# A change to a kernel

A Trainium2 kernel in Tile. Each change is traced through the code before it is run; then its result is given, and at the end why.

## The inputs

From the reference program:

~~~python
D_MODEL = 1024
BATCH = 1
SEQ = 1024
DEPTH = 1
GLA_HEADS = 4
GLA_DV = D_MODEL // GLA_HEADS
GLA_DK = GLA_DV // 2
GLA_RANK = 16
GLA_TAU = 16.0
GLA_CHUNK = 64
SWA_HD = 64
SWA_HEADS = D_MODEL // SWA_HD
SWA_KV_HEADS = 2
SWA_WINDOW = 128
ROPE_DIM = SWA_HD // 4
ROPE_THETA = 500000.0
D_FF = 2816
CONV_W = 3
N_BRANCH = 2
LN_EPS = 1e-5
RMS_EPS = 1e-6
ALPHA = (2.0 * DEPTH) ** 0.25
BETA = (8.0 * DEPTH) ** -0.25
N_MOD = 6
SPLITS = (
    GLA_HEADS * GLA_DK,
    GLA_HEADS * GLA_DK,
    GLA_HEADS * GLA_DV,
    GLA_HEADS * GLA_DV,
    GLA_RANK,
    SWA_HEADS * SWA_HD,
    SWA_KV_HEADS * SWA_HD,
    SWA_KV_HEADS * SWA_HD,
    N_BRANCH * D_MODEL,
)
D_IN = sum(SPLITS)
SPLIT_POINTS = tuple(int(v) for v in np.cumsum(SPLITS)[:-1])
kernel_name = "hybrid_gla_swa_convffn_deepnorm_adaln"
_first_inputs = setup_inputs
_narrow_inputs = setup_inputs
~~~

The reference program's inputs, by name, type and shape:

~~~text
x: float32 [1, 1024, 1024]
c: float32 [1, 1024]
positions: int32 [1, 1024]
w_ada: float32 [1, 1024, 6144]
b_ada: float32 [1, 6144]
w_in: float32 [1, 1024, 6416]
gla_w_lr: float32 [1, 16, 512]
gla_b_lr: float32 [1, 512]
gla_norm_g: float32 [1, 256]
swa_sinks: float32 [1, 16]
w_o: float32 [1, 1024, 1024]
ln1_g: float32 [1, 1024]
ln1_b: float32 [1, 1024]
w_up: float32 [1, 1024, 5632]
conv_w: float32 [1, 3, 5632]
conv_b: float32 [1, 5632]
w_down: float32 [1, 2816, 1024]
ln2_g: float32 [1, 1024]
ln2_b: float32 [1, 1024]
~~~

## The kernel

This version passes the check below.

~~~python
import heapq
from contextlib import ExitStack
import numpy as np
import concourse.bass as bass
import concourse.tile as tile
from concourse import mybir
from concourse._compat import with_exitstack
F32 = mybir.dt.float32
F32R = mybir.dt.float32r
F16 = mybir.dt.float16
BF16 = mybir.dt.bfloat16
I32 = mybir.dt.int32
AF = mybir.ActivationFunctionType
ALU = mybir.AluOpType
PSUM = bass.MemoryType.PSUM
P = 128
S = 1024
D = 1024
NT = S // P
NK = D // P
DFF = 2816
NFF = DFF // P
GH = 4
DK = 128
ALPHA = 2.0 ** 0.25
LN_EPS = 1e-5
RMS_EPS = 1e-6
PSCALE = 2.0 ** 14
KV_SPLIT = (2, 2, 2, 2)
N_LAST = 3
def _constants():
    t = np.arange(P)[:, None]
    i = np.arange(P)[None, :]
    ch = (t // 64) == (i // 64)
    mid = (i // 64) * 64 + 31
    e1 = (ch & (t <= i)).astype(np.float32) - (ch & (t <= mid)).astype(np.float32)
    e3 = (t <= i).astype(np.float32)
    eye = np.eye(P, dtype=np.float32)
    cst = np.concatenate([e1, e3, eye], axis=1).astype(np.float32)
    half = 8
    inv = np.power(np.float32(500000.0), -(np.arange(0, 16, 2, dtype=np.float32) / np.float32(16.0)),
                   dtype=np.float32)
    return cst, np.ascontiguousarray(np.broadcast_to(inv[None, :], (P, half)))
def _pieces(w, kt_per, cols):
    return w.reshape(NK // kt_per, kt_per, P, cols).transpose(0, 2, 1, 3).reshape(-1, P, kt_per * cols)
def _layout(a):
    w_in = a["w_in"][0]
    qa, ka, va, ra, lra, qb, kb, vb, gates = np.split(
        w_in, np.cumsum([512, 512, 1024, 1024, 16, 1024, 128, 128])[:8], axis=1)
    ga, gb = gates[:, :D], gates[:, D:]
    kv = np.concatenate([kb, vb, lra], axis=1).reshape(NK, P, 272).transpose(1, 0, 2)
    wkv = np.ascontiguousarray(kv)
    big = []
    cols = lambda w, g: w[:, 256 * g:256 * g + 256]
    for g in range(4):
        big.append(_pieces(cols(gb, g), 2, 256))
        big.append(_pieces(cols(qb, g), 2, 256))
    for h in range(GH):
        ks = slice(128 * h, 128 * h + 128)
        big.append(_pieces(cols(ra, h), 2, 256))
        big.append(_pieces(np.concatenate([qa[:, ks], ka[:, ks]], axis=1), 2, 256))
        big.append(_pieces(cols(ga, h), 2, 256))
        big.append(_pieces(cols(va, h), 2, 256))
    w_o = a["w_o"][0]
    big.append(_pieces(w_o[:, 0:256], 2, 256))
    big.append(_pieces(w_o[:, 256:512], 2, 256))
    big.append(_pieces(w_o[:, 512:1024], 1, 512))
    w_up = a["w_up"][0]
    for i in range(NFF):
        sl = slice(P * i, P * i + P)
        big.append(_pieces(np.concatenate([w_up[:, sl], w_up[:, DFF + P * i:DFF + P * i + P]], axis=1), 2, 256))
    wbig = np.concatenate(big, axis=0)
    wdn = a["w_down"][0].reshape(NFF, P, 2, 512).transpose(0, 2, 1, 3)
    wa = a["w_ada"][0]
    ada1 = np.concatenate([wa[:, 0:D].reshape(NK, P, NK, P), wa[:, D:2 * D].reshape(NK, P, NK, P)], axis=3)
    ada1 = ada1.reshape(2, 4, P, NK, 256).transpose(3, 0, 2, 1, 4).reshape(2 * NK, P, 1024)
    ada2 = wa[:, 2 * D:].reshape(NK, P, 4, D).transpose(2, 0, 1, 3).reshape(4 * NK, P, D)
    cst, inv = _constants()
    cw = a["conv_w"][0].reshape(3, 2 * NFF, P).transpose(2, 1, 0).reshape(P, 6 * NFF)
    cb = a["conv_b"][0].reshape(2 * NFF, P).T
    col = lambda v: v.reshape(-1, P).T
    ba = a["b_ada"][0]
    pv = np.concatenate([col(a["c"][0]), col(ba[0:D]), col(ba[D:2 * D]), col(ba[3 * D:4 * D]), col(ba[4 * D:5 * D]),
                         cw, cb], axis=1)
    bc = lambda v: np.broadcast_to(v[None, :], (P, v.shape[0]))
    sm = np.concatenate([bc(a["swa_sinks"][0]), inv, bc(a["gla_norm_g"][0])], axis=1)
    lr = np.concatenate([a["gla_w_lr"][0], a["gla_b_lr"]], axis=0)
    rows = np.stack([bc(ba[2 * D:3 * D]), bc(ba[5 * D:6 * D]), bc(a["ln1_g"][0]), bc(a["ln1_b"][0]),
                     bc(a["ln2_g"][0]), bc(a["ln2_b"][0])])
    pos = a["positions"].reshape(NT, P).T
    return dict(x=a["x"][0], pos=pos, wkv=wkv, wbig=wbig, wdn=wdn, ada1=ada1, ada2=ada2, cst=cst, pv=pv, sm=sm,
                lr=lr, rows=rows)
_NAMES = ["x", "pos", "wkv", "wbig", "wdn", "ada1", "ada2", "cst", "pv", "sm", "lr", "rows"]
@with_exitstack
def hybrid_layer_kernel(ctx: ExitStack, tc: tile.TileContext, x, pos, wkv, wbig, wdn, ada1, ada2, cst, pv, sm, lr,
                        rows, out):
    nc = tc.nc
    act, dve, pool, pe, sp = nc.scalar, nc.vector, nc.gpsimd, nc.tensor, nc.sync
    ctx.enter_context(tc.manual_schedule(engines={mybir.EngineType.PE}))
    cp = ctx.enter_context(tc.tile_pool(name="cp", bufs=1))
    hp = ctx.enter_context(tc.tile_pool(name="hp", bufs=4))
    yp = ctx.enter_context(tc.tile_pool(name="yp", bufs=8))
    wp = ctx.enter_context(tc.tile_pool(name="wp", bufs=8))
    sq = ctx.enter_context(tc.tile_pool(name="sq", bufs=3))
    ps = ctx.enter_context(tc.tile_pool(name="ps", bufs=2, space=PSUM))
    def ps1(name="pj"):
        return ps.tile([P, 512], F32, name=name, tag=name)
    def ps2():
        return ps.tile([P, 1024], F32, name="w2", tag="w2")
    ident = cp.tile([P, P], F32, name="ident")
    pv_sb = cp.tile([P, 40 + 8 * NFF], F32, name="pv_sb")
    sm_sb = cp.tile([P, 16 + 8 + 256], F32, name="sm_sb")
    pos_sb = cp.tile([P, NT], I32, name="pos_sb")
    sp.dma_start(pv_sb, pv)
    sp.dma_start(ident, cst[:, 256:384])
    sp.dma_start(pos_sb, pos)
    sp.dma_start(sm_sb, sm)
    ccum = cp.tile([P, 256], F32R, name="ccum")
    identr = cp.tile([P, P], F32R, name="identr")
    act.copy(out=identr, in_=ident)
    sinks = sm_sb[:, 0:16]
    invf = sm_sb[:, 16:24]
    gn4 = sm_sb[:, 24:280]
    act.mul(out=gn4, in_=gn4, mul=0.25)
    ones = cp.tile([P, P], F32, name="ones")
    pool.memset(ones, 1.0)
    mhalf = cp.tile([P, 1], F32, name="mhalf")
    pool.memset(mhalf, -0.5)
    ring = cp.tile([P, P], F32, name="ring")
    pool.memset(ring, 1.0)
    pool.affine_select(out=ring, in_=ring, pattern=[[-1, P]], compare_op=ALU.is_ge, fill=0.0, base=0,
                       channel_multiplier=1)
    diag = cp.tile([P, P], F32, name="diag")
    pool.memset(diag, 1.0)
    pool.affine_select(out=diag, in_=diag, pattern=[[1, P]], compare_op=ALU.is_ge, fill=0.0, base=0,
                       channel_multiplier=-1)
    pool.memset(diag[0:64, 64:128], 0.0)
    ring_m = ring.bitcast(I32).unsqueeze(1).to_broadcast([P, 4, P])
    diag_m = diag.bitcast(I32)
    a_sb = []
    for i in range(2):
        t_ = cp.tile([P, P], F32, name=f"a_sb{i}")
        pool.memset(t_, 0.0)
        a_sb.append(t_)
    mods = cp.tile([P, 4, NK], F32, name="mods")
    gate = cp.tile([P, D], F32, name="gate")
    csil = cp.tile([P, NK], F32, name="csil")
    ct = cp.tile([P, NK], F32, name="ct")
    act.activation(out=ct, in_=pv_sb[:, 0:8], func=AF.Tanh, scale=0.5)
    dve.scalar_tensor_tensor(out=csil, in0=ct, scalar=1.0, in1=pv_sb[:, 0:8], op0=ALU.add, op1=ALU.mult)
    dve.tensor_scalar(out=csil, in0=csil, scalar1=0.5, scalar2=None, op0=ALU.mult)
    cos2 = cp.tile([P, NT, 2, 8], F32, name="cos2")
    sin2 = cp.tile([P, NT, 2, 8], F32, name="sin2")
    def rope_tables(tp):
        posf = tp.tile([P, NT], F32, name="posf", bufs=1)
        dve.tensor_copy(posf, pos_sb)
        ang = tp.tile([P, NT, 8], F32, name="ang", bufs=1)
        for t in range(NT):
            dve.tensor_scalar(out=ang[:, t], in0=invf, scalar1=posf[:, t:t + 1], scalar2=None, op0=ALU.mult)
        magic = 12582912.0
        n = tp.tile([P, NT, 8], F32, name="rn", bufs=1)
        dve.tensor_scalar(out=n, in0=ang, scalar1=float(np.float32(1.0 / (2.0 * np.pi))), scalar2=magic, op0=ALU.mult,
                          op1=ALU.add)
        dve.tensor_scalar(out=n, in0=n, scalar1=-magic, scalar2=None, op0=ALU.add)
        rem = 2.0 * np.pi
        r = ang
        for bits in (8, 11, 11, 24):
            if bits == 24:
                c_ = float(np.float32(rem))
            else:
                e = np.floor(np.log2(abs(rem)))
                q = 2.0 ** (e - bits + 1)
                c_ = float(np.round(rem / q) * q)
            rem -= c_
            dve.scalar_tensor_tensor(out=r, in0=n, scalar=-c_, in1=r, op0=ALU.mult, op1=ALU.add)
        pi_f = 3.1415925
        dve.tensor_scalar(out=r, in0=r, scalar1=pi_f, scalar2=-pi_f, op0=ALU.min, op1=ALU.max)
        act.activation(out=sin2[:, :, 1, :], in_=r, func=AF.Sin)
        rc_ = tp.tile([P, NT, 8], F32, name="rcos", bufs=1)
        dve.scalar_tensor_tensor(out=rc_, in0=r, scalar=-1.0, in1=r, op0=ALU.mult, op1=ALU.max)
        dve.tensor_scalar(out=rc_, in0=rc_, scalar1=-1.0, scalar2=float(np.float32(np.pi / 2)), op0=ALU.mult,
                          op1=ALU.add)
        act.activation(out=cos2[:, :, 0, :], in_=rc_, func=AF.Sin)
        dve.tensor_copy(cos2[:, :, 1, :], cos2[:, :, 0, :])
        dve.tensor_scalar(out=sin2[:, :, 0, :], in0=sin2[:, :, 1, :], scalar1=-1.0, scalar2=None, op0=ALU.mult)
    class Stream:
        def __init__(self):
            self.items = []
            self.tiles = []
        def add(self, src, shape, fold=None, wd=False):
            self.items.append((src, shape, fold, wd))
            return len(self.items) - 1
        def emit_to(self, n):
            while len(self.tiles) <= min(n, len(self.items) - 1):
                src, shape, fold, wd = self.items[len(self.tiles)]
                k, c = shape
                st = wp.tile([P, k, c], F32, name="wst", tag="wst", bufs=4)
                if wd:
                    hi, lo = (wd_pool[0].tile([P, k, c], F32R, name="wd" + hl, tag="wd" + hl, bufs=2) for hl in "hl")
                else:
                    hi, lo = (wp.tile([P, k, c], F32R, name=n_, tag=n_) for n_ in ("whi", "wlo"))
                sp.dma_start(st, src.rearrange("p (k c) -> p k c", k=k))
                lo_eng = pool
                if fold is not None:
                    v, sl = fold
                    assert v in gate_done, v
                    (dve if v == 0 else pool).tensor_tensor(
                        out=st, in0=st, in1=gate[:, sl].unsqueeze(1).to_broadcast([P, k, c]), op=ALU.mult)
                    if v == 0 and c == 512 and len(self.tiles) % 2:
                        lo_eng = dve
                act.copy(out=hi, in_=st)
                lo_eng.tensor_tensor(out=lo, in0=st, in1=hi.bitcast(F32), op=ALU.subtract)
                self.tiles.append((hi, lo))
        def get(self, n, ahead=4):
            self.emit_to(n + ahead)
            return self.tiles[n]
    gate_done = set()
    wd_pool = []
    ws = Stream()
    wi = 0
    kv_ids = []
    k0 = 0
    for k in KV_SPLIT:
        kv_ids.append(ws.add(wkv[:, k0:k0 + k, :].rearrange("p k c -> p (k c)"), (k, 272)))
        k0 += k
    def add_group(fold=None, shape=(2, 256), n=4):
        nonlocal wi
        ids = []
        for _ in range(n):
            ids.append(ws.add(wbig[wi], shape, fold))
            wi += 1
        return ids
    g_gb, g_qb = [], []
    for g in range(4):
        g_gb.append(add_group())
        g_qb.append(add_group())
    g_r, g_ga, g_qk, g_v = [], [], [], []
    for h in range(GH):
        g_r.append(add_group())
        g_qk.append(add_group())
        g_ga.append(add_group())
        g_v.append(add_group())
    g_o = [add_group(fold=(0, slice(0, 256))), add_group(fold=(0, slice(256, 512))),
           add_group(fold=(0, slice(512, 1024)), shape=(1, 512), n=8)]
    dn_early = range(0, NFF - N_LAST)
    up_id, dn_id = {}, {}
    def add_down(i, wd):
        dn_id[i] = [ws.add(wdn[i, hf], (1, 512), (3, slice(512 * hf, 512 * hf + 512)), wd) for hf in range(2)]
    for i in range(NFF):
        up_id[i] = add_group()
        if i - 1 in dn_early:
            add_down(i - 1, True)
    for i in range(NFF - N_LAST, NFF):
        add_down(i, i == NFF - N_LAST)
    def kslice(ids, kt):
        base = 0
        for w_ in ids:
            n = ws.items[w_][1][0]
            if kt < base + n:
                hi, lo = ws.tiles[w_]
                return hi[:, kt - base, :], lo[:, kt - base, :]
            base += n
        raise IndexError
    now = [0.0]
    queue = []
    serial = [0]
    def at(delay, cost, fn, base=None):
        serial[0] += 1
        heapq.heappush(queue, ((now[0] if base is None else base) + delay, serial[0], cost, fn))
    def run_due():
        while queue and queue[0][0] <= now[0]:
            _, _, cost, fn = heapq.heappop(queue)
            now[0] += cost
            fn()
    def unit(mm, cost, evac):
        for kt in range(NK):
            mm(kt)
            now[0] += cost
            if kt < NK - 1:
                run_due()
        evac()
        run_due()
    def new_halves(name):
        return [[hp.tile([P, 4, NK, P], F32R, name=f"{name}{hl}", tag="h") for hl in "hl"] for _ in range(2)]
    def tm_mm(hT, t, ids, acc, kt):
        ah, al = hT[t // 4]
        wh, wl = kslice(ids, kt)
        lh, ll = ah[:, t % 4, kt, :], al[:, t % 4, kt, :]
        pe.matmul(acc, lhsT=lh, rhs=wh, start=(kt == 0), stop=False)
        pe.matmul(acc, lhsT=lh, rhs=wl, start=False, stop=False)
        pe.matmul(acc, lhsT=ll, rhs=wh, start=False, stop=(kt == NK - 1))
    def tm_unit(hT, t, ids, acc, evac):
        unit(lambda kt: tm_mm(hT, t, ids, acc, kt), 3 * acc.shape[-1] * 4.25e-4, evac)
    def ch_unit(hT, hf, ids, cs, acc, evac):
        ah, al = hT[hf]
        def mm(kt):
            wh, wl = kslice(ids, kt)
            wh, wl = wh[:, cs], wl[:, cs]
            pe.matmul(acc, lhsT=wh, rhs=ah[:, :, kt, :], start=(kt == 0), stop=False)
            pe.matmul(acc, lhsT=wh, rhs=al[:, :, kt, :], start=False, stop=False)
            pe.matmul(acc, lhsT=wl, rhs=ah[:, :, kt, :], start=False, stop=(kt == NK - 1))
        unit(mm, 0.65, evac)
    def norm_scalars(mv, eps):
        rs = sq.tile([P, 1], F32, name="rs")
        nb = sq.tile([P, 1], F32, name="nb")
        pool.tensor_scalar(out=rs, in0=mv[:, 1:2], scalar1=eps, scalar2=None, op0=ALU.add)
        pool.tensor_tensor(out=rs, in0=rs, in1=mhalf, op=ALU.pow)
        dve.scalar_tensor_tensor(out=nb, in0=mv[:, 0:1], scalar=-1.0, in1=rs, op0=ALU.mult, op1=ALU.mult)
        return rs, nb
    def ln_scalars(src):
        st = sq.tile([P, 2, 6], F32, name="bst")
        for i in range(2):
            dve.bn_stats(out=st[:, i], in_=src[:, 512 * i:512 * i + 512])
        mv = sq.tile([P, 2], F32, name="mv")
        dve.bn_aggr(out=mv, in_=st.rearrange("p a b -> p (a b)"))
        return norm_scalars(mv, LN_EPS)
    def to_half(hT, hf, kt, xns, sc, sh, tp, tp_ps, lo_eng, xb):
        for t in range(4):
            pe.transpose(out=tp_ps[:, t * P:(t + 1) * P], in_=xns[t][:, kt * P:(kt + 1) * P], identity=ident)
        hi, lo = hT[hf][0][:, :, kt, :], hT[hf][1][:, :, kt, :]
        hf32 = tp.tile([P, 4, P], F32, name="xt", tag="xt", bufs=xb)
        act.activation(out=hf32, in_=tp_ps.rearrange("p (a b) -> p a b", a=4), func=AF.Identity,
                       scale=sc[:, kt:kt + 1], bias=sh[:, kt:kt + 1])
        dve.tensor_copy(hi, hf32)
        lo_eng.tensor_tensor(out=lo, in0=hf32, in1=hi.bitcast(F32), op=ALU.subtract)
    def col_sum(acc, n, dst, b, pt):
        for j in range(n):
            pe.matmul(pt[:, 2 * j:2 * j + 2], lhsT=acc[:, j * P:(j + 1) * P], rhs=ones[:, 0:2], start=True, stop=True)
        dve.tensor_tensor(out=dst, in0=pt[:, 0:2 * n].rearrange("p (n two) -> p n two", two=2)[:, :, 0], in1=b,
                          op=ALU.add)
    y = [None] * NT
    lrT = cp.tile([17, S], F32, name="lrT")
    pool.memset(lrT, 1.0)
    hT = new_halves("h")
    s3ctx = ExitStack()
    s3a = s3ctx.enter_context(tc.tile_pool(name="s3a", bufs=1, side="right"))
    kst = [[s3a.tile([P, S], F32R, name=f"k{hl}{kv}", bufs=1) for hl in "hl"] for kv in range(2)]
    v3 = [s3a.tile([P, 2, 3, 64], BF16, name=f"v3_{t}", bufs=1) for t in range(NT)]
    def rope(q, nh, t, s3):
        ta = s3.tile([P, 4, 16], F32, name="ta")
        tb = s3.tile([P, 4, 2, 8], F32, name="tb")
        c_b = cos2[:, t].rearrange("p a b -> p (a b)").unsqueeze(1).to_broadcast([P, nh, 16])
        dve.tensor_tensor(out=ta[:, 0:nh], in0=q[:, :, 0:16], in1=c_b, op=ALU.mult)
        dve.tensor_tensor(out=tb[:, 0:nh, 0, :], in0=q[:, :, 8:16],
                          in1=sin2[:, t, 0, :].unsqueeze(1).to_broadcast([P, nh, 8]), op=ALU.mult)
        dve.tensor_tensor(out=tb[:, 0:nh, 1, :], in0=q[:, :, 0:8],
                          in1=sin2[:, t, 1, :].unsqueeze(1).to_broadcast([P, nh, 8]), op=ALU.mult)
        dve.tensor_tensor(out=q[:, :, 0:16], in0=ta[:, 0:nh], in1=tb[:, 0:nh].rearrange("p h a b -> p h (a b)"),
                          op=ALU.add)
    def kv_evac(t, acc):
        kf = s1.tile([P, 2, 64], F32, name="kf", tag="kf", bufs=3)
        act.copy(out=kf.rearrange("p a b -> p (a b)"), in_=acc[:, 0:128])
        lf = s1.tile([P, 16], F32, name="lf", bufs=4)
        act.copy(out=lf, in_=acc[:, 256:272])
        vf = s1.tile([P, 128], F32, name="vf", tag="on")
        act.copy(out=vf, in_=acc[:, 128:256])
        vv = vf.rearrange("p (a b) -> p a b", a=2)
        act.copy(out=v3[t][:, :, 0, :], in_=vv)
        dve.tensor_tensor(out=vv, in0=vv, in1=v3[t][:, :, 0, :], op=ALU.subtract)
        act.copy(out=v3[t][:, :, 1, :], in_=vv)
        dve.tensor_tensor(out=v3[t][:, :, 2, :], in0=vv, in1=v3[t][:, :, 1, :], op=ALU.subtract)
        rope(kf, 2, t, s1)
        kd = s1.tile([P, 2, 2, 2, 64], F32R, name="kd", bufs=2)
        for rep in range(2):
            act.copy(out=kd[:, 0, :, rep, :], in_=kf)
            dve.tensor_tensor(out=kd[:, 1, :, rep, :], in0=kf, in1=kd[:, 0, :, 0, :].bitcast(F32), op=ALU.subtract)
        def tr():
            w2 = ps2()
            kt_ps, lt_ps = w2[:, 0:512], w2[:, 512:1024]
            for hl in range(2):
                for kv in range(2):
                    i = 2 * hl + kv
                    pe.transpose(out=kt_ps.bitcast(F32R)[:, i * P:(i + 1) * P],
                                 in_=kd[:, hl, kv].rearrange("p a b -> p (a b)"), identity=identr)
            for hl in range(2):
                for kv in range(2):
                    i = 2 * hl + kv
                    act.copy(out=kst[kv][hl][:, t * P:(t + 1) * P], in_=kt_ps[:, i * P:(i + 1) * P])
            pe.transpose(out=lt_ps[0:16, 0:P], in_=lf, identity=ident)
            act.copy(out=lrT[0:16, t * P:(t + 1) * P], in_=lt_ps[0:16, 0:P])
        return tr
    s1ctx = ExitStack()
    s1 = s1ctx.enter_context(tc.tile_pool(name="s1", bufs=2))
    s3 = None
    if True:
        xn = []
        for t in range(NT):
            x_sb = yp.tile([P, D], F32, name="y")
            sp.dma_start(x_sb, x[t * P:(t + 1) * P, :])
            xn.append(x_sb)
        cc = s1.tile([P, 256], F32, name="aw", tag="aw", bufs=4)
        sp.dma_start(cc, cst[:, 0:256])
        act.copy(out=ccum, in_=cc)
        ws.emit_to(0)
        for t in range(NT):
            rs, nb = ln_scalars(xn[t])
            act.activation(out=xn[t], in_=xn[t], func=AF.Identity, scale=rs, bias=nb)
        rope_tables(s1)
        tr_ps = ps2()
        kv_ps = ps2()
        kv_acc = [ps1("pj"), ps1("pj"), ps1("m"), ps1("m"), kv_ps[:, 0:512]]
        for cch in range(NK):
            acc = s1.tile([P, 256], F32, name="acc1")
            for piece in range(4):
                aw = s1.tile([P, 2, 256], F32, name="aw", tag="aw", bufs=4)
                sp.dma_start(aw, ada1[2 * cch + piece // 2, :, (piece % 2) * 512:(piece % 2) * 512 + 512]
                             .rearrange("p (k c) -> p k c", k=2))
                for k in range(2):
                    kt = 2 * piece + k
                    if kt == 0:
                        dve.tensor_scalar(out=acc, in0=aw[:, k], scalar1=csil[:, kt:kt + 1], scalar2=None, op0=ALU.mult)
                    else:
                        dve.scalar_tensor_tensor(out=acc, in0=aw[:, k], scalar=csil[:, kt:kt + 1], in1=acc,
                                                 op0=ALU.mult, op1=ALU.add)
            if cch in (0, 2, 4):
                ws.emit_to(1 + cch // 2)
            pt = kv_ps[:, 512 + 4 * cch:516 + 4 * cch]
            col_sum(acc, 1, mods[:, 0, cch:cch + 1], pv_sb[:, 8 + cch:9 + cch], pt)
            col_sum(acc[:, 128:256], 1, mods[:, 1, cch:cch + 1], pv_sb[:, 16 + cch:17 + cch], pt[:, 2:4])
            dve.tensor_scalar(out=mods[:, 1, cch:cch + 1], in0=mods[:, 1, cch:cch + 1], scalar1=1.0, scalar2=None,
                              op0=ALU.add)
            for hf in range(2):
                to_half(hT, hf, cch, xn[4 * hf:4 * hf + 4], mods[:, 1], mods[:, 0], s1,
                        tr_ps[:, 512 * hf:512 * hf + 512], pool, 2)
            for t in range(5):
                tm_mm(hT, t, kv_ids, kv_acc[t][:, 0:272], cch)
        early = [4, 0, 1, 2, 3]
        kv_tr = {n: kv_evac(early[n], kv_acc[early[n]]) for n in range(2)}
        def late(n):
            kv_tr[n]()
            if n < 3:
                kv_tr[n + 2] = kv_evac(early[n + 2], kv_acc[early[n + 2]])
        for n in range(5):
            at(1.2 + 1.5 * n, 0.35, lambda n=n: late(n))
    for t in range(5, NT):
        acc = ps1()
        ws.get(kv_ids[-1])
        tm_unit(hT, t, kv_ids, acc[:, 0:272], lambda: at(3.0, 0.35, kv_evac(t, acc)))
    def ada_part(v, kt):
        for hf in range(2):
            cs = slice(512 * hf, 512 * hf + 512)
            aw = wp.tile([P, 512], F32, name="aw2", tag="wst", bufs=4)
            sp.dma_start(aw, ada2[v * NK + kt][:, cs])
            if kt == 0:
                dve.tensor_scalar(out=gate[:, cs], in0=aw, scalar1=csil[:, kt:kt + 1], scalar2=None, op0=ALU.mult)
            else:
                dve.scalar_tensor_tensor(out=gate[:, cs], in0=aw, scalar=csil[:, kt:kt + 1], in1=gate[:, cs],
                                         op0=ALU.mult, op1=ALU.add)
    def ada_end(v):
        if v == 1:
            col_sum(gate, NK, mods[:, 2], pv_sb[:, 24:32], ps1("m"))
        elif v == 2:
            col_sum(gate, NK, mods[:, 3], pv_sb[:, 32:40], ps1("m"))
            dve.tensor_scalar(out=mods[:, 3], in0=mods[:, 3], scalar1=1.0, scalar2=None, op0=ALU.add)
        else:
            for i in range(2):
                cs = slice(512 * i, 512 * i + 512)
                br = wp.tile([P, 512], F32, name="aw2", tag="wst", bufs=4)
                sp.dma_start(br, rows[0 if v == 0 else 1][:, cs])
                pt = ps1("m")
                pe.matmul(pt, lhsT=ones, rhs=gate[:, cs], start=True, stop=True)
                dve.tensor_tensor(out=gate[:, cs], in0=pt, in1=br, op=ALU.add)
            gate_done.add(v)
    def attn_q(g, t, acc):
        qf = s3.tile([P, 4, 64], F32, name="qf")
        act.copy(out=qf.rearrange("p a b -> p (a b)"), in_=acc[:, 0:256])
        rope(qf, 4, t, s3)
        qs = s3.tile([P, 4, 2, 64], F32R, name="qs", tag="qs")
        dve.tensor_copy(qs[:, :, 0, :], qf)
        dve.tensor_tensor(out=qs[:, :, 1, :], in0=qf, in1=qs[:, :, 0, :].bitcast(F32), op=ALU.subtract)
        box = {}
        def tr():
            qt_ps = ps1("m")
            for i in range(4):
                pe.transpose(out=qt_ps.bitcast(F32R)[:, i * P:(i + 1) * P],
                             in_=qs[:, i].rearrange("p a b -> p (a b)"), identity=identr)
            box["qT"] = s3.tile([P, 4, P], F32R, name="qT", bufs=1)
            act.copy(out=box["qT"].rearrange("p a b -> p (a b)"), in_=qt_ps)
        at(4.0, 0.22, tr)
        at(5.6, 0.87, lambda: attn_s(g, t, box))
        at(12.2, 0.45, lambda: attn_p(g, t, box))
        at(18.2, 1.15, lambda: attn_o(g, t, box))
    def attn_s(g, t, box):
        qT = box["qT"]
        kh, kl = kst[g // 2]
        lo_k = (t - 1) * P if t > 0 else 0
        cur = P if t > 0 else 0
        sc = ps2()
        for i in range(4):
            o_ = sc[:, i * 256:(i + 1) * 256]
            pe.matmul(o_, lhsT=qT[:, i, :], rhs=kh[:, lo_k:lo_k + 256], start=True, stop=False)
            pe.matmul(o_, lhsT=qT[:, i, :], rhs=kl[:, lo_k:lo_k + 256], start=False, stop=True)
        sc4 = sc.rearrange("p (h k) -> p h k", h=4)
        ss = s3.tile([P, 4, P], F32, name="ss")
        if t > 0:
            act.copy(out=ss, in_=sc4[:, :, 0:P])
        else:
            pool.memset(ss, -3.0e38)
        dve.copy_predicated(out=ss, mask=ring_m, data=sc4[:, :, cur:cur + P])
        mx = sq.tile([P, 4], F32, name="mx")
        dve.reduce_max(out=mx, in_=ss, axis=mybir.AxisListType.X)
        sk = sinks[:, 4 * g:4 * g + 4]
        m_ = sq.tile([P, 4], F32, name="m_")
        dve.scalar_tensor_tensor(out=m_, in0=mx, scalar=0.125, in1=sk, op0=ALU.mult, op1=ALU.max)
        nm = sq.tile([P, 4], F32, name="nm")
        dve.tensor_scalar(out=nm, in0=m_, scalar1=-1.0, scalar2=None, op0=ALU.mult)
        den = sq.tile([P, 4], F32, name="den")
        for i in range(4):
            act.activation(out=ss[:, i], in_=ss[:, i], func=AF.Exp, scale=0.125, bias=nm[:, i:i + 1],
                           accum_out=den[:, i:i + 1])
        es = sq.tile([P, 4], F32, name="es")
        dve.tensor_tensor(out=es, in0=sk, in1=m_, op=ALU.subtract)
        act.activation(out=es, in_=es, func=AF.Exp)
        dve.tensor_tensor(out=den, in0=den, in1=es, op=ALU.add)
        rc = sq.tile([P, 4], F32, name="rc", bufs=5)
        dve.reciprocal(out=rc, in_=den)
        dve.tensor_scalar(out=rc, in0=rc, scalar1=0.5 / PSCALE, scalar2=None, op0=ALU.mult)
        box["p"], box["rc"] = ss, rc
    def attn_p(g, t, box):
        pt = ps1("m")
        for i in range(4):
            pe.transpose(out=pt[:, i * P:(i + 1) * P], in_=box["p"][:, i], identity=ident)
        pt4 = pt.rearrange("p (h k) -> p h k", h=4)
        ph = s3.tile([P, 4, P], F16, name="ph", bufs=1)
        pl = s3.tile([P, 4, P], F16, name="pl", bufs=1)
        act.mul(out=ph, in_=pt4, mul=PSCALE)
        dve.scalar_tensor_tensor(out=pl, in0=pt4, scalar=PSCALE, in1=ph, op0=ALU.mult, op1=ALU.subtract)
        parts = []
        for nm_, src in (("h", ph), ("l", pl)):
            c_ = s3.tile([P, 4, P], F16, name=f"pc{nm_}", bufs=1)
            pool.affine_select(out=c_, in_=src, pattern=[[0, 4], [1, P]], compare_op=ALU.is_ge, fill=0.0, base=0,
                               channel_multiplier=-1)
            if t > 0:
                pool.affine_select(out=src, in_=src, pattern=[[0, 4], [-1, P]], compare_op=ALU.is_gt, fill=0.0,
                                   base=0, channel_multiplier=1)
            parts.append((c_, src))
        box["parts"] = parts
    def attn_o(g, t, box):
        parts, kv = box["parts"], g // 2
        ov = ps1("m")
        for i in range(4):
            o_ = ov[:, i * 64:(i + 1) * 64]
            mms = []
            for which, tt in ((0, t), (1, t - 1)):
                if tt < 0:
                    continue
                for hl, nv in ((0, 3), (1, 2)):
                    for j in range(nv):
                        mms.append((parts[hl][which][:, i, :], v3[tt][:, kv, j, :]))
            for n, (l_, r_) in enumerate(mms):
                pe.matmul(o_, lhsT=l_, rhs=r_, start=(n == 0), stop=(n == len(mms) - 1))
        on = s3.tile([P, 4, 64], F32, name="on", bufs=1)
        dve.tensor_tensor(out=on, in0=ov[:, 0:256].rearrange("p (h d) -> p h d", h=4),
                          in1=box["rc"].unsqueeze(2).to_broadcast([P, 4, 64]), op=ALU.mult)
        ys = y[t][:, 256 * g:256 * g + 256]
        dve.scalar_tensor_tensor(out=ys, in0=ys, scalar=1.0, in1=on.rearrange("p h d -> p (h d)"), op0=ALU.add,
                                 op1=ALU.mult)
    s2ctx = ExitStack()
    s2 = None
    yT = None
    wlr = None
    def log_decay(h, hf, las):
        lg = ps1("m")
        for t in range(4):
            tt = 4 * hf + t
            pe.matmul(lg[:, t * P:(t + 1) * P], lhsT=lrT[:, tt * P:(tt + 1) * P], rhs=wlr[:, h * P:(h + 1) * P],
                      start=True, stop=True)
        la = s2.tile([P, 4, P], F32, name="la")
        mn = la.rearrange("p a b -> p (a b)")
        dve.tensor_scalar(out=mn, in0=lg, scalar1=0.0, scalar2=None, op0=ALU.min)
        ee = s2.tile([P, 512], F32, name="ee", bufs=1)
        dve.scalar_tensor_tensor(out=ee, in0=mn, scalar=2.0, in1=lg, op0=ALU.mult, op1=ALU.subtract)
        act.activation(out=ee, in_=ee, func=AF.Exp)
        act.activation(out=ee, in_=ee, func=AF.Ln, bias=1.0)
        pool.tensor_tensor(out=mn, in0=mn, in1=ee, op=ALU.subtract)
        las[hf] = la
    def split(src, name, n, lo_eng, bufs=2, f32_src=None):
        hi = s2.tile([P, n], F32R, name=name + "h", bufs=bufs)
        lo = s2.tile([P, n], F32R, name=name + "l", bufs=bufs)
        act.copy(out=hi, in_=src)
        lo_eng.tensor_tensor(out=lo, in0=src, in1=hi.bitcast(F32), op=ALU.subtract)
        return hi, lo
    def mm3(out_, a_, b_, start, stop):
        for i, (l_, r_) in enumerate(((a_[0], b_[0]), (a_[0], b_[1]), (a_[1], b_[0]))):
            pe.matmul(out_, lhsT=l_, rhs=r_, start=start and i == 0, stop=stop and i == 2)
    SC = 1.0 / 16.0
    def gla_e(h, t, box):
        lf = box["la"][t // 4][:, t % 4, :]
        lh, ll = split(lf, "la", P, pool)
        w2 = ps2()
        pe.matmul(w2[:, 0:256], lhsT=lh, rhs=ccum, start=True, stop=False)
        pe.matmul(w2[:, 0:256], lhsT=ll, rhs=ccum, start=False, stop=True)
        e_ = s2.tile([P, 2, P], F32, name="E")
        act.activation(out=e_.rearrange("p a b -> p (a b)"), in_=w2[:, 0:256], func=AF.Exp, scale=SC)
        gc = sq.tile([P, 4], F32, name="gc", bufs=4)
        dve.tensor_scalar(out=gc[:, 0:1], in0=w2[:, 191:192], scalar1=SC, scalar2=None, op0=ALU.mult)
        dve.tensor_scalar(out=gc[:, 1:2], in0=w2[:, 191:192], scalar1=-SC, scalar2=None, op0=ALU.mult)
        dve.tensor_scalar(out=gc[:, 2:3], in0=w2[:, 255:256], scalar1=SC, scalar2=None, op0=ALU.mult)
        kk = s2.tile([P, 3, P], F32, name="kk")
        e2 = kk
        act.activation(out=e2[:, 0], in_=w2[:, 0:128], func=AF.Exp, scale=-SC)
        act.activation(out=e2[:, 1, 0:64], in_=w2[:, 128:192], func=AF.Exp, scale=-SC, bias=gc[:, 0:1])
        act.activation(out=e2[:, 1, 64:128], in_=w2[:, 192:256], func=AF.Exp, scale=SC, bias=gc[:, 1:2])
        act.activation(out=e2[:, 2], in_=w2[:, 128:256], func=AF.Exp, scale=-SC, bias=gc[:, 2:3])
        tl = t % 4
        q_ = box["q"][t // 4][:, tl * P:(tl + 1) * P]
        k_ = box["k"][t // 4][:, tl * P:(tl + 1) * P]
        dve.tensor_copy(gc[:, 3:4], e_[:, 1, 127:128])
        qq = e_
        dve.tensor_tensor(out=qq, in0=q_.unsqueeze(1).to_broadcast([P, 2, P]), in1=e_, op=ALU.mult)
        dve.tensor_tensor(out=kk[:, 0], in0=k_, in1=e2[:, 0], op=ALU.mult)
        pool.tensor_tensor(out=kk[:, 1, 0:64], in0=k_[:, 0:64], in1=e2[:, 1, 0:64], op=ALU.mult)
        pool.tensor_tensor(out=kk[:, 1, 64:128], in0=q_[:, 64:128], in1=e2[:, 1, 64:128], op=ALU.mult)
        dve.tensor_tensor(out=kk[:, 2], in0=k_, in1=e2[:, 2], op=ALU.mult)
        box[t] = dict(w2=w2, qq=qq, kk=kk, dec=gc[:, 3:4])
    def gla_a(h, t, box):
        b = box[t]
        w2, qq, kk = b["w2"], b["qq"], b["kk"]
        a_ps = w2[:, 512:640]
        pe.matmul(a_ps, lhsT=kk[:, 0], rhs=qq[:, 0, :], start=True, stop=True)
        x_ps = w2[0:64, 640:704]
        pe.matmul(x_ps, lhsT=kk[:, 1, 0:64], rhs=kk[:, 1, 64:128], start=True, stop=True)
        kt_ps = w2[:, 704:832]
        pe.transpose(out=kt_ps, in_=kk[:, 2], identity=ident)
        am = a_sb[t % 2]
        dve.copy_predicated(out=am, mask=diag_m, data=a_ps)
        act.copy(out=am[0:64, 64:128], in_=x_ps)
        b["ko"] = split(kt_ps, "ko", P, dve)
        b["am"] = split(am, "am", P, pool)
        if t > 0:
            b["qi"] = split(qq[:, 1, :], "qi", P, pool)
    def gla_o(h, t, box):
        b = box.pop(t)
        sg = box["sg"][t]
        o_ps = ps1("m")[:, 0:256]
        mm3(o_ps, b["am"], b["v"], True, t == 0)
        if t > 0:
            mm3(o_ps, b["qi"], box["st"][1], False, True)
        if t < NT - 1:
            st_ps = ps1("m")[:, 0:256]
            mm3(st_ps, b["ko"], b["v"], True, True)
            new = s2.tile([P, 256], F32, name="state")
            if t == 0:
                dve.tensor_copy(new, st_ps)
            else:
                dve.scalar_tensor_tensor(out=new, in0=box["st"][0], scalar=b["dec"], in1=st_ps,
                                         op0=ALU.mult, op1=ALU.add)
            box["st"] = (new, split(new, "st", 256, pool, bufs=1))
        junk = mp.tile([P, 256], F32, name="th", tag="th")
        ms = sq.tile([P, 1], F32, name="ms")
        act.activation(out=junk, in_=o_ps, func=AF.Square, accum_out=ms)
        pool.tensor_scalar(out=ms, in0=ms, scalar1=1.0 / 256.0, scalar2=RMS_EPS, op0=ALU.mult, op1=ALU.add)
        pool.tensor_tensor(out=ms, in0=ms, in1=mhalf, op=ALU.pow)
        dve.scalar_tensor_tensor(out=sg, in0=o_ps, scalar=ms, in1=sg, op0=ALU.mult, op1=ALU.mult)
        ys = y[t][:, 256 * h:256 * h + 256]
        pool.tensor_tensor(out=ys, in0=ys, in1=sg, op=ALU.add)
    def y_transpose(t):
        w2 = ps2()
        for kt in range(NK):
            pe.transpose(out=w2[:, kt * P:(kt + 1) * P], in_=y[t][:, kt * P:(kt + 1) * P], identity=ident)
        w3 = w2.rearrange("p (k c) -> p k c", k=NK)
        hi, lo = yT[t // 4][0][:, t % 4], yT[t // 4][1][:, t % 4]
        act.copy(out=hi, in_=w3)
        dve.tensor_tensor(out=lo, in0=w3, in1=hi.bitcast(F32), op=ALU.subtract)
    def r_evac(box, t, acc):
        th = mp.tile([P, 256], F32, name="th", tag="th")
        act.activation(out=th, in_=acc, func=AF.Tanh, scale=0.5)
        sg = mp.tile([P, 256], F32, name="sg", bufs=10)
        dve.scalar_tensor_tensor(out=sg, in0=th, scalar=1.0, in1=acc, op0=ALU.add, op1=ALU.mult)
        box["sg"].append(sg)
    def ga_evac(box, t, acc):
        th = mp.tile([P, 256], F32, name="th", tag="th")
        act.activation(out=th, in_=acc, func=AF.Tanh, scale=0.5)
        sg = box["sg"][t]
        dve.scalar_tensor_tensor(out=sg, in0=th, scalar=1.0, in1=sg, op0=ALU.add, op1=ALU.mult)
        pool.tensor_tensor(out=sg, in0=sg, in1=gn4, op=ALU.mult)
    def qk_evac(box, key, scl, acc):
        tl = s2.tile([P, 512], F32, name="qkT", bufs=4)
        act.mul(out=tl, in_=acc, mul=scl)
        box[key].append(tl)
    boxes = [{"sg": [], "q": [], "k": [], "la": [None, None]} for _ in range(GH)]
    def gb_unit(g, t):
        if t == 0:
            ws.get(g_gb[g][-1])
        if g == 0:
            y[t] = yp.tile([P, D], F32, name="y")
        acc = ps1()
        tm_unit(hT, t, g_gb[g], acc[:, 0:256],
                lambda: act.activation(out=y[t][:, 256 * g:256 * g + 256], in_=acc[:, 0:256], func=AF.Tanh, scale=0.5))
        if g > 0:
            ada_part((1, 2, 0)[g - 1], t)
            if t == NT - 1:
                at(3.0, 3.4 if g < 3 else 1.7, lambda v=(1, 2, 0)[g - 1]: ada_end(v))
    def qb_unit(g, t):
        if t == 0:
            ws.get(g_qb[g][-1])
        acc = ps1()
        tm_unit(hT, t, g_qb[g], acc[:, 0:256], lambda: attn_q(g, t, acc))
    def r_unit(h, t):
        if t == 0:
            ws.get(g_r[h][-1])
        acc = ps1()
        tm_unit(hT, t, g_r[h], acc[:, 0:256], lambda: r_evac(boxes[h], t, acc[:, 0:256]))
    def ga_unit(h, t):
        if t == 0:
            ws.get(g_ga[h][-1])
        acc = ps1()
        tm_unit(hT, t, g_ga[h], acc[:, 0:256], lambda: ga_evac(boxes[h], t, acc[:, 0:256]))
    def qk_units(h):
        box = boxes[h]
        ws.get(g_qk[h][-1])
        at(0.5, 0.87, lambda: log_decay(h, 0, box["la"]))
        at(10.5, 0.87, lambda: log_decay(h, 1, box["la"]))
        for hf in range(2):
            for key, cs, scl in (("q", slice(0, 128), DK ** -0.5), ("k", slice(128, 256), 1.0)):
                acc = ps1()
                ch_unit(hT, hf, g_qk[h], cs, acc, lambda: qk_evac(box, key, scl, acc))
    def v_unit(h, t):
        box = boxes[h]
        if t == 0:
            ws.get(g_v[h][-1])
        if t + 1 < NT:
            at(0.3, 0.22, lambda: gla_e(h, t + 1, box))
            at(3.5, 0.45, lambda: gla_a(h, t + 1, box))
        acc = ps1()
        def evac():
            box[t]["v"] = split(acc[:, 0:256], "v", 256, dve)
            at(3.0, 0.98, lambda: gla_o(h, t, box))
        tm_unit(hT, t, g_v[h], acc[:, 0:256], evac)
    LEAD = 4
    for t in range(LEAD):
        gb_unit(0, t)
    assert not queue
    s1ctx.close()
    mpctx = ExitStack()
    mp = mpctx.enter_context(tc.tile_pool(name="mp", bufs=2, reuse_waits="tile"))
    s3 = s3ctx.enter_context(tc.tile_pool(name="s3", bufs=2, side="right", reuse_waits="tile"))
    for n in range(4 * NT):
        qb_unit(n // NT, n % NT)
        m_ = n + LEAD
        if m_ < 4 * NT:
            gb_unit(m_ // NT, m_ % NT)
        else:
            r_unit(0, m_ - 4 * NT)
    for t in range(LEAD, NT):
        r_unit(0, t)
    now[0] += 30.0
    run_due()
    assert not queue
    s3ctx.close()
    s2 = s2ctx.enter_context(tc.tile_pool(name="s2", bufs=2, side="right", reuse_waits="tile"))
    wlr = s2.tile([17, 512], F32, name="wlr", bufs=1)
    sp.dma_start(wlr, lr)
    x1 = [None] * NT
    def new_yT(hf):
        return [hp.tile([P, 4, NK, P], F32R, name=f"yT{hl}", tag="h") for hl in "hl"]
    def o_evac(t, xt, c0, n, acc):
        dve.scalar_tensor_tensor(out=x1[t][:, c0:c0 + n], in0=xt[:, 0:n], scalar=ALPHA, in1=acc[:, 0:n],
                                 op0=ALU.mult, op1=ALU.add)
    def o_unit(t, ids, c0, n, tp, name, after=None):
        xt = tp.tile([P, n], F32, name=name, tag=name, bufs=3 if name == "xt" else None)
        sp.dma_start(xt, x[t * P:(t + 1) * P, c0:c0 + n])
        acc = ps1()
        def evac():
            o_evac(t, xt, c0, n, acc)
            if after is not None:
                after()
        tm_unit(yT, t, ids, acc[:, 0:n], evac)
    s4 = None
    def wo_unit(n, t):
        if t == 0:
            ws.get(g_o[n][-1], 0)
        if n == 0:
            x1[t] = yp.tile([P, D], F32, name="y")
        o_unit(t, g_o[n], 256 * n, 256, mp if s4 is None else s4, "th" if s4 is None else "xt")
    for h in range(GH):
        if h > 0:
            for t in range(LEAD, NT):
                r_unit(h, t)
        qk_units(h)
        at(0.3, 0.22, lambda: gla_e(h, 0, boxes[h]))
        at(3.5, 0.45, lambda: gla_a(h, 0, boxes[h]))
        for t in range(LEAD):
            ga_unit(h, t)
        for t in range(NT):
            if h == GH - 1 and t >= LEAD:
                if t == LEAD:
                    yT = [new_yT(0), None]
                at(0.2, 0.87, lambda t=t: y_transpose(t - LEAD))
            v_unit(h, t)
            if t < LEAD:
                ga_unit(h, t + LEAD)
            elif h < GH - 1:
                r_unit(h + 1, t - LEAD)
            else:
                wo_unit(0, t - LEAD)
    yT[1] = new_yT(1)
    for t in range(4):
        at((0.3, 2.0, 4.0, 9.5)[t], 0.87, lambda t=t: y_transpose(4 + t))
    for n, t in ((1, 0), (1, 1), (0, 4), (1, 2), (0, 5), (1, 3), (0, 6), (1, 4), (0, 7)):
        wo_unit(n, t)
    assert not queue
    s2ctx.close()
    mpctx.close()
    fa = ctx.enter_context(tc.tile_pool(name="fa", bufs=2, side="right", reuse_waits="tile"))
    s4ctx = ExitStack()
    s4 = s4ctx.enter_context(tc.tile_pool(name="s4", bufs=2, side="right", reuse_waits="tile"))
    g1b = s4.tile([P, D], F32, name="g1b", bufs=1)
    b1b = s4.tile([P, D], F32, name="b1b", bufs=1)
    sp.dma_start(g1b, rows[2])
    sp.dma_start(b1b, rows[3])
    for t in range(5, NT):
        wo_unit(1, t)
    ws.get(g_o[2][-1])
    xn2 = [None] * NT
    h2 = [None, None]
    def ln_chain(t):
        rs, nb = ln_scalars(x1[t])
        act.activation(out=x1[t], in_=x1[t], func=AF.Identity, scale=rs, bias=nb)
        dve.tensor_tensor(out=x1[t], in0=x1[t], in1=g1b, op=ALU.mult)
        (pool if t != NT - 1 else dve).tensor_tensor(out=x1[t], in0=x1[t], in1=b1b, op=ALU.add)
        rs, nb = ln_scalars(x1[t])
        nm = "fh" if t % 2 else "fl"
        xn2[t] = fa.tile([P, D], F32, name=nm, tag=nm, bufs=3)
        act.activation(out=xn2[t], in_=x1[t], func=AF.Identity, scale=rs, bias=nb)
    def h2_part(hf, kt):
        if h2[hf] is None:
            h2[hf] = [hp.tile([P, 4, NK, P], F32R, name=f"h2{hl}", tag="h") for hl in "hl"]
        to_half(h2, hf, kt, xn2[4 * hf:4 * hf + 4], mods[:, 3], mods[:, 2], s4, ps1("m"), dve if kt % 2 else pool, 3)
    for t in range(NT):
        o_unit(t, g_o[2], 512, 512, s4, "xt", lambda: ln_chain(t))
        if t == 3:
            for kt in range(NK):
                at(10.0 + 1.2 * kt, 0.45, lambda kt=kt: h2_part(0, kt))
    fb = None
    g2b = b2b = None
    def conv(u, ch, hf):
        wv = pv_sb[:, 40 + 3 * ch:43 + 3 * ch]
        bv = pv_sb[:, 40 + 6 * NFF + ch:41 + 6 * NFF + ch]
        c0 = 512 * hf
        c_ = fa.tile([P, 512], F32, name="cv", bufs=4)
        act.activation(out=c_, in_=u[:, c0:c0 + 512], func=AF.Identity, scale=wv[:, 2:3], bias=bv)
        for lag in (1, 2):
            z = lag if hf == 0 else 0
            dve.scalar_tensor_tensor(out=c_[:, z:512], in0=u[:, c0 + z - lag:c0 + 512 - lag],
                                     scalar=wv[:, 2 - lag:3 - lag], in1=c_[:, z:512], op0=ALU.mult, op1=ALU.add)
        return c_
    fts = {}
    def up(i):
        ws.get(up_id[i][-1], 4 if i else 0)
        us = [ps2(), ps2()]
        cs = [None, None]
        fh = fa.tile([P, S], F32R, name="fh", tag="fh", bufs=3)
        fl = fa.tile([P, S], F32R, name="fl", tag="fl", bufs=3)
        fts[i] = (fh, fl)
        def evac(j, hf):
            cs[j] = conv(us[j], i + j * NFF, hf)
            if j == 0:
                act.activation(out=cs[0], in_=cs[0], func=AF.Gelu)
            else:
                sl = slice(512 * hf, 512 * hf + 512)
                dve.tensor_tensor(out=cs[1], in0=cs[0], in1=cs[1], op=ALU.mult)
                act.copy(out=fh[:, sl], in_=cs[1])
                pool.tensor_tensor(out=fl[:, sl], in0=cs[1], in1=fh[:, sl].bitcast(F32), op=ALU.subtract)
        for j, hf in ((0, 0), (1, 0), (0, 1), (1, 1)):
            ch_unit(h2, hf, up_id[i], slice(128 * j, 128 * j + 128), us[j][:, 512 * hf:512 * hf + 512],
                    lambda: evac(j, hf))
    def down_piece(blk, t, hf):
        ts_ = slice(t * P, (t + 1) * P)
        cs = slice(512 * hf, 512 * hf + 512)
        acc = ps1("m" if hf else "pj")
        n = 0
        for i in blk:
            fh, fl = fts[i]
            wh, wl = ws.tiles[dn_id[i][hf]]
            for l_, r_ in ((fh, wh), (fh, wl), (fl, wh)):
                pe.matmul(acc, lhsT=l_[:, ts_], rhs=r_[:, 0, :], start=(n == 0), stop=(n == 3 * len(blk) - 1))
                n += 1
        xs = x1[t][:, cs]
        if blk[0] == 0:
            dve.scalar_tensor_tensor(out=xs, in0=xs, scalar=ALPHA, in1=acc, op0=ALU.mult, op1=ALU.add)
        else:
            dve.tensor_tensor(out=xs, in0=xs, in1=acc, op=ALU.add)
    def finish(t):
        rs, nb = ln_scalars(x1[t])
        for hf in range(2):
            cs = slice(512 * hf, 512 * hf + 512)
            xs = x1[t][:, cs]
            act.activation(out=xs, in_=xs, func=AF.Identity, scale=rs, bias=nb)
            dve.tensor_tensor(out=xs, in0=xs, in1=g2b[hf], op=ALU.mult)
            (dve if t == NT - 1 and hf else pool).tensor_tensor(out=xs, in0=xs, in1=b2b[hf], op=ALU.add)
            sp.dma_start(out[t * P:(t + 1) * P, cs], xs)
    for v in range(NFF):
        if v == 0:
            for kt in range(NK):
                at(4.0 + 1.4 * kt, 0.45, lambda kt=kt: h2_part(1, kt))
                at(6.0 + 1.5 * kt, 0.0, lambda kt=kt: ada_part(3, kt))
            at(19.5, 1.7, lambda: ada_end(3))
        if v - 2 in dn_early:
            ws.get(dn_id[v - 2][-1], 0)
            for j in range(16):
                at(4.0 + 1.55 * j, 0.65, lambda j=j, v=v: down_piece([v - 2], j // 2, j % 2))
        up(v)
        if v == 0:
            assert not queue
            s4ctx.close()
            fb = ctx.enter_context(tc.tile_pool(name="fb", bufs=1, side="right", reuse_waits="tile"))
            wd_pool.append(fb)
    at(0.0, 0.0, lambda: None)
    now[0] += 100.0
    run_due()
    last = [i for i in range(NFF) if i not in dn_early]
    for i in last:
        ws.get(dn_id[i][-1], 0)
    g2b = [wp.tile([P, 512], F32, name="wst", tag="wst", bufs=4) for _ in range(2)]
    b2b = [wp.tile([P, 512], F32, name="wst", tag="wst", bufs=4) for _ in range(2)]
    for hf in range(2):
        sp.dma_start(g2b[hf], rows[4][:, 512 * hf:512 * hf + 512])
        sp.dma_start(b2b[hf], rows[5][:, 512 * hf:512 * hf + 512])
    for t in range(NT):
        for hf in range(2):
            down_piece(last, t, hf)
        finish(t)
def kernel(**inputs):
    import concourse.bacc as bacc
    from concourse.bass_utils import run_bass_kernel_spmd
    arrs = _layout({k: np.asarray(v) for k, v in inputs.items()})
    nc = bacc.Bacc("TRN2", target_bir_lowering=False, num_devices=1)
    arrays, args = {}, []
    for name in _NAMES:
        a = np.ascontiguousarray(arrs[name])
        arrays[f"in_{name}"] = a
        args.append(nc.dram_tensor(f"in_{name}", a.shape, mybir.dt.from_np(a.dtype), kind="ExternalInput").ap())
    args.append(nc.dram_tensor("out_0", (S, D), F32, kind="ExternalOutput").ap())
    with tile.TileContext(nc) as tc:
        hybrid_layer_kernel(tc, *args)
    r = run_bass_kernel_spmd(nc, [arrays], core_ids=[0])
    return r.results[0]["out_0"].reshape(1, S, D)
~~~

## The check

Each version is built for the chip and then run in the instruction-level simulator with its race detector on. The run must end, and the outputs must be finite and agree with the reference within bounds. A version can fail by a data race, a semaphore race, a deadlock, NaN or inf, wrong values, a read of memory that it has not written, or a refusal by the build. The simulator fills memory that was never written with NaN and refuses most reads of bytes that still belong to an earlier tile. Tile gives a tile its slot at its first write; tiles of one tag take their slots in the order in which the code first writes them, while other ready work may be reordered; a deadlock over slots is found when the kernel is built. The race detector takes semaphore waits and drains, with what follows from them, as order. Queue order serves between TensorE's matmuls and transposes, except in the row-tile case below; on another engine it does not order a compute instruction's write after an earlier compute instruction's read, whatever the distance. It also counts as data races, when nothing orders them, two engines on one PSUM bank and 32-partition quadrant, reads included; two matmuls from different row tiles of one tiling mode into one bank and quadrant; and two Pool instructions in which different Q7 cores both read or both write the same 16 partitions, the cores being counted from each operand's start partition. A wait on an engine's compute instruction covers its earlier compute instructions. Most reads of SBUF or PSUM bytes last written under another tensor's name are refused, padding included.

## Change 1, to the kernel above

~~~diff
--- before.py
+++ after.py
@@ -28,6 +28,8 @@
 PSCALE = 2.0 ** 14
 KV_SPLIT = (2, 2, 2, 2)
 N_LAST = 3
+ADA_D = 3.0
+ADA_E = 8.0
 def _constants():
     t = np.arange(P)[:, None]
     i = np.arange(P)[None, :]
@@ -436,11 +438,16 @@
         acc = ps1()
         ws.get(kv_ids[-1])
         tm_unit(hT, t, kv_ids, acc[:, 0:272], lambda: at(3.0, 0.35, kv_evac(t, acc)))
-    def ada_part(v, kt):
+    def ada_part(v, kt, delay=0.0):
         for hf in range(2):
             cs = slice(512 * hf, 512 * hf + 512)
             aw = wp.tile([P, 512], F32, name="aw2", tag="wst", bufs=4)
             sp.dma_start(aw, ada2[v * NK + kt][:, cs])
+            if delay:
+                at(delay, 0.0, lambda aw=aw, cs=cs: ada_acc(aw, cs, kt))
+            else:
+                ada_acc(aw, cs, kt)
+    def ada_acc(aw, cs, kt):
             if kt == 0:
                 dve.tensor_scalar(out=gate[:, cs], in0=aw, scalar1=csil[:, kt:kt + 1], scalar2=None, op0=ALU.mult)
             else:
@@ -462,10 +469,10 @@
                 dve.tensor_tensor(out=gate[:, cs], in0=pt, in1=br, op=ALU.add)
             gate_done.add(v)
     def attn_q(g, t, acc):
-        qf = s3.tile([P, 4, 64], F32, name="qf")
+        qf = s3.tile([P, 4, 64], F32, name="qf", bufs=1)
         act.copy(out=qf.rearrange("p a b -> p (a b)"), in_=acc[:, 0:256])
         rope(qf, 4, t, s3)
-        qs = s3.tile([P, 4, 2, 64], F32R, name="qs", tag="qs")
+        qs = s3.tile([P, 4, 2, 64], F32R, name="qs", bufs=1)
         dve.tensor_copy(qs[:, :, 0, :], qf)
         dve.tensor_tensor(out=qs[:, :, 1, :], in0=qf, in1=qs[:, :, 0, :].bitcast(F32), op=ALU.subtract)
         box = {}
@@ -491,7 +498,7 @@
             pe.matmul(o_, lhsT=qT[:, i, :], rhs=kh[:, lo_k:lo_k + 256], start=True, stop=False)
             pe.matmul(o_, lhsT=qT[:, i, :], rhs=kl[:, lo_k:lo_k + 256], start=False, stop=True)
         sc4 = sc.rearrange("p (h k) -> p h k", h=4)
-        ss = s3.tile([P, 4, P], F32, name="ss")
+        ss = s3.tile([P, 4, P], F32, name="ss", bufs=3)
         if t > 0:
             act.copy(out=ss, in_=sc4[:, :, 0:P])
         else:
@@ -688,9 +695,9 @@
         tm_unit(hT, t, g_gb[g], acc[:, 0:256],
                 lambda: act.activation(out=y[t][:, 256 * g:256 * g + 256], in_=acc[:, 0:256], func=AF.Tanh, scale=0.5))
         if g > 0:
-            ada_part((1, 2, 0)[g - 1], t)
+            ada_part((1, 2, 0)[g - 1], t, ADA_D)
             if t == NT - 1:
-                at(3.0, 3.4 if g < 3 else 1.7, lambda v=(1, 2, 0)[g - 1]: ada_end(v))
+                at(ADA_E, 3.4 if g < 3 else 1.7, lambda v=(1, 2, 0)[g - 1]: ada_end(v))
     def qb_unit(g, t):
         if t == 0:
             ws.get(g_qb[g][-1])
~~~

### Trace

1. The hunks in order.
   - Constants `ADA_D = 3.0` and `ADA_E = 8.0`.
   - `ada_part` gains `delay`. Its DMA into `aw` (tag "wst", 4 slots in `wp`) stays, and the accumulate into `gate` moves into `ada_acc`, queued by `at` when a delay is given.
   - In `s3`, `qf` goes from 2 slots to 1, `qs` from 2 to 1 (its explicit tag dropped) and `ss` from 2 to 3.
   - `gb_unit` passes `ADA_D`, and `ada_end` is queued at 8.0 instead of 3.0.

2. Closures. `lambda aw=aw, cs=cs: ada_acc(aw, cs, kt)` binds the loop values, and `kt` is the argument of that one call. `ada_acc` is defined in the enclosing function before any unit runs. Operands and engine (DVE, SBUF, [P,1] scalar) are as before. The later call `ada_part(3, kt)` has delay 0 and is unchanged. This closes.

3. Does the `gate` order survive? Let T be the end of gb(g,7). The accumulates for kt=7 have key T+3 and `ada_end` has key T+8. Before the next `ada_part(v',0)` two units run, qb and gb(g+1,0), each costing 8·3·256·4.25e-4 = 2.611. So the next kt=0 accumulate has key at least T+5.222+3 = T+8.222, behind T+8 in the heap. The two halves share a key and are ordered by `serial`. The overwrite of `gate` stays after the matmuls that read it.

4. `qs` with one slot. It is written at the evac at time E and last read by `tr`, keyed E+4.0. The next evac comes at least 5.22 later, and `run_due` after kt=6 of that unit already sees E+2.611+2.285 = E+4.896, so `tr` is emitted before the next `qs`. `qs(n+1)` waits only for a PE instruction that is already earlier. `qf` is read only by DVE work, which itself waits on the earlier `qs`. No cycle here. `ss` gains a slot. Bytes in `s3`: -1024 -2048 +2048 = -1024, so space shrinks.

5. Who holds "wst"? A staging tile `st` is released only after `act.copy(out=hi, in_=st)` and the `lo` subtraction, and those need slots of tags "whi" and "wlo", 8 each. With two groups of four pieces live, an emitted-ahead third group sits in all four "wst" slots until a group is finished on PE. Does any delayed tile now stand behind such a group?

6. The cases v=1 and v=2. gb(1,7) is at n=11. Its `aw` tiles stand behind the g_gb[2] staging tiles, which were emitted at qb(1,0) and are freed once gb(1,7) is done. gb(2,0) emits g_qb[2] staging tiles, which come after those `aw` tiles in tag order. `ada_end(1)` allocates no "wst" tile, and its `col_sum` needs only the earlier `aw` tiles. The same holds for v=2. These close.

7. The case v=0. gb(3,7) is at n=27 (m_=31) and ends at T. Then n=28 runs `qb_unit(3,4)` and, since m_=32, `r_unit(0,0)`, whose first line is `ws.get(g_r[0][-1])` with ahead=4. That emits the four pieces of g_qk[0], four `st` tiles of "wst". At that moment the eight "whi" slots belong to g_qb[3] (four) and g_r[0] (four, emitted ahead at qb(3,0) and first used now). Every g_qb[3] piece is read by every `qb_unit(3,t)` up to t=7, which is n=31. So the `hi` of g_qk[0] cannot be written, and the four `st` tiles cannot be released, until the matmuls of qb(3,7) have run.

8. When does `ada_end(0)` come relative to that `ws.get`? Its key is T+8. qb(3,4) costs 2.611 plus the attention callbacks that fall due in it. One tile's callbacks cost 0.22+0.87+0.45+1.15 = 2.69, and they recur once per qb/gb pair, so even a full set inside this unit gives T+5.3. `ada_end(0)` is therefore not popped before r_unit(0,0) begins, and its tiles come after the four `st` tiles in code order. With the former 3.0 the pop came inside qb(3,4): 2.611 plus a callback passes 3. There `br` stood ahead of the g_qk[0] staging, behind only g_r[0], whose slots gb(3,7) had freed.

9. What `ada_end(0)` needs: `br = wp.tile([P, 512], F32, name="aw2", tag="wst", bufs=4)` twice, and `pt = ps1("m")` twice. Each pt is freed by `dve.tensor_tensor(out=gate[:, cs], in0=pt, in1=br, op=ALU.add)`. Tiles of one tag are first written in code order, so both `br` DMAs wait for slots held by the four g_qk[0] `st` tiles, hence for qb(3,7) on PE.

10. Does PE reach qb(3,7)? PE is under `manual_schedule`, so its instructions stay in code order. Tag "m" has two slots (`ps` bufs=2), and after the two `pe.matmul(pt, lhsT=ones, ...)` both hold pts that await `br`. `ada_end(0)` is popped around T+8, about the end of n=28 or the start of n=29, since two units and one callback set come to T+7.9. Following it and before n=31 come `tr`, `attn_p` and `attn_o` of qb(3,4) and its neighbours, each with `ps1("m")` and a PE write. The first of these needs a slot of "m", hence the DVE add, hence `br`.

11. The cycle: PE write to the next "m" tile → release of pt → DVE add → `br` DMA → "wst" slot → release of a g_qk[0] `st` → `hi` slot in "whi" → matmuls of qb(3,7) → later on PE than that write. Could a fifth "wst" slot or an earlier g_r[0] release break it? Tag "wst" has 4 slots. g_r[0] is used through r_unit(0,7), later still. Could DVE reorder around it? Each link is a data or slot dependency, so reordering ACT, DVE or SP does not help.

12. Weighing. The delayed accumulates and the `s3` slot changes close. Moving `ada_end(0)` past `ws.get(g_r[0][-1])` makes a slot cycle through "wst", "whi" and "m" that holds on every schedule, and it would be met at build, before any simulation. The forecast is a deadlock.

Verdict before the run: it deadlocks (chance of passing: 6 in 100).

### Result

The version deadlocked.

~~~text
DeadlockException: Deadlock detected!
Tile whi_5823 (needed by I-5826, InstTensorCopy from kernel.py::213) is waiting for a slot of tag 'whi' (without tag= or offset=, a tile's tag is its name) of pool 'wp' (bufs=8); all of that tag's slots are held by whi_4474, whi_4480, whi_4486, whi_4492, whi_5031, whi_5037, whi_5043, whi_5049.
Tile aw2_5923 (needed by I-5924, InstDMACopy from kernel.py::466) is waiting for a slot of tag 'wst' of pool 'wp' (bufs=4); all of that tag's slots are held by wst_5822, wst_5828, wst_5834, wst_5840.
Tile m_5933 (needed by I-5934, InstMatmult from kernel.py::482) is waiting for a slot of tag 'm' (without tag= or offset=, a tile's tag is its name) of pool 'ps' (bufs=2); all of that tag's slots are held by m_5925, m_5930.
If the tiles on a line above must be live at the same time, raise bufs= for their tag or give some of them another tag.
  line 942, in kernel: with tile.TileContext(nc) as tc:
~~~

## Trying a fix

Steps 7 to 11 found this fault: whi_5823 waits behind eight held "whi" slots, aw2_5923 behind the four "wst" staging tiles wst_5822 to wst_5840, and m_5933 behind m_5925 and m_5930. The repair has to put `ada_end(0)` before `ws.get(g_r[0][-1])`; only that call allocates `br`.

~~~diff
--- before.py
+++ after.py
@@ -698,5 +698,5 @@
             ada_part((1, 2, 0)[g - 1], t, ADA_D)
             if t == NT - 1:
-                at(ADA_E, 3.4 if g < 3 else 1.7, lambda v=(1, 2, 0)[g - 1]: ada_end(v))
+                at(ADA_E if g < 3 else ADA_D, 3.4 if g < 3 else 1.7, lambda v=(1, 2, 0)[g - 1]: ada_end(v))
     def qb_unit(g, t):
         if t == 0:
~~~

Both last accumulates and `ada_end(0)` now have key T+3; `serial` keeps the accumulates first. Inside qb(3,4), 2.611 plus tr, attn_p and attn_s (1.54) passes 3, so both `br` precede the g_qk[0] staging. The delays for v=1 and v=2 stay, with the next kt=0 accumulate at T+8.222 or later. The remaining risk is a second fault in the one-slot `qf` or `qs`, which the deadlock could have hidden; their releases precede the next use on PE. Chance of passing: 88 in 100.

The patched version passed the check.

The run confirms that the build no longer deadlocks and the outputs agree; the patched version was not run on a chip. The patch cures the fault and gives up the 8.0 delay of `ada_end(0)`. "only that call allocates `br`" is false: `ada_end(3)` does too. "has to put `ada_end(0)`" is too strong: by the code, creating both `br` tiles and issuing their DMAs in `ada_part` at kt=7 would serve, since a tile gets its slot at its first write. "the next use on PE" does not fit `qf`, which PE never reads; its last readers are on DVE. The untouched hunks were not tested alone.

## Why change 1 failed

The rule that decides the case comes from the check's text: tiles of one tag are first written in the order in which the code writes them, and a deadlock over slots is found at build. Before the change, the delay 3.0 put both `br` tiles ahead of the g_qk[0] staging tiles.

On a chip. The build stops while the instructions are being ordered, so no program exists and nothing reaches a chip.

The trace in hindsight. The cause was reached correctly; steps 7 to 11 decided it, step 8 above all. Step 2's "before any unit runs" is too wide: the kv `tm_unit` calls for t = 5 to 7 run before `ada_acc` is defined, but none of them calls it. In step 8, "2.611 plus a callback passes 3" needs more than `tr`: 2.611+0.22 = 2.831, and `attn_p` brings it to 3.281. Its "behind only g_r[0]" leaves out the `aw` tiles of `ada_part(0, kt)`, which also come before `br` on "wst"; their accumulates do not wait for qb(3,7). In step 11, "Each link is a data or slot dependency" is false for one link: the "m" write comes before the matmuls of qb(3,7) by the code order that `manual_schedule` keeps on PE. Reordering ACT, DVE or SP does not change that order, so the conclusion stands. Recounted: 8·3·256·4.25e-4 = 2.611; one set of callbacks 2.69; sum 5.30, below 8; two units plus one set 7.91; `s3` shrinks by 1024 bytes.

Step 10 left open which callback writes "m" first, which its argument did not need. The deadlock stopped the build before the delayed accumulates and the `s3` slot counts could be simulated. The patched version keeps both and passes, so neither brought a second fault there.

To carry over. When a queued callback that allocates a tile is delayed, check which look-ahead `ws.get` now comes before it in code order on the same tag, and whether those tiles can be released before the manually ordered PE needs the callback's result.
